# A change to a kernel

A Trainium2 kernel in Tile. Each change is traced through the code before it is run; then its result is given, and at the end why.

## The inputs

From the reference program:

~~~python
D_MODEL = 1024
BATCH = 1
SEQ = 512
DEPTH = 2
GRID_W = 64
CTX_LEN = 256
N_MIXERS = 3
N_MOD = 6
NORM_EPS = 1e-6
D_RNN = D_MODEL
RG_BLOCKS = 8
RG_BW = D_RNN // RG_BLOCKS
CONV_W = 4
RG_C = 8.0
HEAD_DIM = 128
N_Q_HEADS = D_MODEL // HEAD_DIM
N_KV_HEADS = 2
GQA_GROUP = N_Q_HEADS // N_KV_HEADS
Q_BLOCK = 128
ROPE_THETA = 10000.0
AXIS_DIM = HEAD_DIM // 2
N_FREQ = AXIS_DIM // 2
CHUNK = 128
D_CM = 2 * D_MODEL
CM_GROUPS = 8
CM_GW = D_CM // CM_GROUPS
N_GROUPS = 4
EXPERTS_PER_GROUP = 8
N_EXPERTS = N_GROUPS * EXPERTS_PER_GROUP
TOP_K = 2
D_EXPERT = 512
MOE_BLOCK = 128
kernel_name = "hybrid_rglru_gqa_gmlp_hmoe_prefix_dit"
~~~

The reference program's inputs, by name, type and shape:

~~~text
x: float32 [1, 512, 1024]
c: float32 [1, 1024]
ctx: float32 [1, 256, 1024]
c_ctx: float32 [1024]
ada_w: float32 [2, 1024, 6144]
ada_b: float32 [2, 6144]
norm_mix_g: float32 [2, 1024]
norm_ffn_g: float32 [2, 1024]
rg_w_in: float32 [1, 1024, 2048]
rg_conv_w: float32 [1, 4, 1024]
rg_conv_b: float32 [1, 1024]
rg_wa: float32 [1, 2, 8, 128, 128]
rg_ba: float32 [1, 2, 1024]
rg_wi: float32 [1, 2, 8, 128, 128]
rg_bi: float32 [1, 2, 1024]
rg_lambda: float32 [1, 2, 1024]
rg_w_out: float32 [1, 1024, 1024]
at_w_qkv: float32 [1, 1024, 1536]
at_q_g: float32 [1, 128]
at_k_g: float32 [1, 128]
at_w_o: float32 [1, 1024, 1024]
cm_w_in: float32 [0, 1024, 4096]
cm_ln_g: float32 [0, 2048]
cm_ln_b: float32 [0, 2048]
cm_w_s: float32 [0, 8, 128, 128]
cm_b_s: float32 [0, 8, 128]
cm_w_out: float32 [0, 2048, 1024]
moe_w_group: float32 [2, 1024, 4]
moe_b_group: float32 [2, 4]
moe_w_router: float32 [2, 1024, 4, 8]
moe_b_router: float32 [2, 4, 8]
moe_w_gate: float32 [2, 32, 1024, 512]
moe_w_up: float32 [2, 32, 1024, 512]
moe_w_down: float32 [2, 32, 512, 1024]
~~~

## The kernel

This version passes the check below. Parts that the changes do not touch are left out, as marked.

~~~python
from contextlib import ExitStack
import numpy as np
import concourse.bass as bass
import concourse.tile as tile
from concourse import mybir
from concourse.masks import make_identity
from concourse._compat import with_exitstack
F32 = mybir.dt.float32
FR = mybir.dt.float32r
BF = mybir.dt.bfloat16
I32 = mybir.dt.int32
AF = mybir.ActivationFunctionType
OP = mybir.AluOpType
AX = mybir.AxisListType
ET = mybir.EngineType
PSUM = bass.MemoryType.PSUM
DRAM = bass.MemoryType.DRAM
P = 128
D = 1024
KD = D // P
SEQ = 512
CTX = 256
TL = SEQ + 2 + CTX
C0 = SEQ + 2
NT0 = (SEQ + CTX) // P
NLAT = SEQ // P
EPS = 1e-6
GRID_W = 64
HD = 128
NEXP = 32
NG = 4
EPG = 8
DE = 512
SLOT = 64
# ... lines 35 to 37 left out
RE = (6, 8)
AT = 6
AT0 = 3
IDLE = 10
PLACE = 3
PICK = 10
# ... lines 44 to 50 stand in the diff
def plan(l):
    parts = [[(p[0] == "*", int(p.strip("*"))) for p in g.split("+")] for g in ORDER[l].split()]
    assert all(sum(m for _, m in g) == P for g in parts)
    f = len(FIXED[l])
# ... lines 55 to 60 stand in the diff
    for g in parts:
        b = []
        for star, m in g:
            if star:
                b.append((f, row, m))
                row += m
# ... lines 67 to 69 left out
            else:
                b.append((left[m].pop(0), 0, m))
        out.append(b)
    assert all(r < f for r, _, _ in out[0])
    return out, size
TOK0 = SEQ + CTX
MAXB = TOK0 // SLOT
class Stream:
# ... lines 78 to 91 left out
    def fill(self, limit=1000):
        while self.next < len(self.todo) and limit > 0 and (not self.hold or self.next < self.hold[0]):
            i = next((i for i in reversed(range(len(self.free))) if self.free[i] > 0 and self.next < self.pools[i][2]), None)
            if i is None:
# ... lines 96 to 103 left out
    def take(self):
        if not self.out:
            self.fill(1)
        t, i = self.out.pop(0)
        return t, i
    def done(self, i):
        self.free[i] += 1
        self.fill()
@with_exitstack
def hybrid_kernel(ctx: ExitStack, tc: tile.TileContext, A, out):
    nc = tc.nc
    ctx.enter_context(tc.manual_schedule())
    V, SC, PE, GP, SY = nc.vector, nc.scalar, nc.tensor, nc.gpsimd, nc.sync
# ... lines 117 to 133 left out
    def load_gu(t, l, e, c):
        w = (A["moe_w_gate"], A["moe_w_up"])[c % 2]
        k0 = c // 2 * 4
        src = w[l, e] if isinstance(e, int) else w[l, bass.ds(e, 1)].rearrange("o d f -> (o d) f")
        SY.dma_start(t.rearrange("p (k f) -> p k f", k=4), src.rearrange("(p k) f -> p k f", k=8)[:, k0:k0 + 4, :])
    def load_dn(t, l, e, c):
        w = A["moe_w_down"]
        src = w[l, e] if isinstance(e, int) else w[l, bass.ds(e, 1)].rearrange("o d f -> (o d) f")
        SY.dma_start(t.rearrange("p (k f) -> p k f", k=2),
                     src.rearrange("(p k) f -> p k f", k=4)[:, 2 * c:2 * c + 2, :])
    def load_dn_half(t, l, e, h):
        w = A["moe_w_down"]
        src = w[l, e] if isinstance(e, int) else w[l, bass.ds(e, 1)].rearrange("o d f -> (o d) f")
# ... lines 147 to 166 left out
    for i in range(4):
        if i:
            S.put(ada_loader(*ada_in_mix[i - 1], 4))
        S.put(cols_loader(A["rg_w_in"][0], D + i * 256, 256, 0, 8))
# ... lines 171 to 177 left out
    for c in range(4):
        S.put(cols_loader(A["rg_w_out"][0], 0, D, c * 2, 2))
# ... lines 180 to 182 left out
    for c, n in ((2, 3), (1, 4), (1, 1), (0, 4), (1, 3), (1, 1)):
        for _ in range(c):
            S.put(qkv.pop(0))
        for _ in range(n):
            S.put(adas.pop(0))
    for c in range(4):
        S.put(cols_loader(A["at_w_o"][0], 0, D, c * 2, 2))
    stream_moe(1)
    cp = ctx.enter_context(tc.tile_pool(name="cp", bufs=1, side="left"))
    dr = ctx.enter_context(tc.tile_pool(name="dr", bufs=1, space=DRAM))
# ... lines 193 to 199 left out
    xin = [yf[:, t * D:(t + 1) * D] for t in range(NT0)]
    for t in range(NT0):
        SC.dma_start(xin[t], A["x"][0, t * P:(t + 1) * P, :] if t < NLAT else A["ctx"][0, (t - NLAT) * P:(t - NLAT + 1) * P, :])
# ... lines 203 to 213 left out
    S.fill()
    ident = cp.tile([P, P], F32, name="ident")
    make_identity(nc, ident)
    iof = cp.tile([P, TOK0], F32, name="iof")
    GP.iota(iof, pattern=[[1, TOK0]], base=0, channel_multiplier=0, allow_small_or_imprecise_dtypes=True)
    bonus = cp.tile([P, 2, NEXP], F32, name="bonus")
    GP.memset(bonus, 0.0)
    for l in range(2):
        for i, e in enumerate(FIXED[l]):
            GP.memset(bonus[:, l, e:e + 1], 8192.0 / 2 ** i)
    caps = []
    for l in range(2):
        c_ = cp.tile([P, NEXP], F32, name=f"caps{l}")
        cap = plans[l][1]
        a = 0
        while a < NEXP:
# ... lines 230 to 232 left out
            GP.memset(c_[:, a:b], float(cap[a]))
            a = b
        caps.append(c_)
    rnk = cp.tile([P, EPG], F32, name="rnk")
    GP.iota(rnk, pattern=[[-1, EPG]], base=EPG, channel_multiplier=0, allow_small_or_imprecise_dtypes=True)
    pid = cp.tile([P, 1], F32, name="pid")
    GP.iota(pid, pattern=[[0, 1]], base=0, channel_multiplier=1, allow_small_or_imprecise_dtypes=True)
    ones = cp.tile([P, P], BF, name="ones")
    GP.memset(ones, 1.0)
    tri = cp.tile([P, P], BF, name="tri")
    V.tensor_scalar(tri, iof[:, 0:P], pid, None, op0=OP.is_gt)
    bonc = cp.tile([NEXP, 2], F32, name="bonc")
    V.memset(bonc, 0.0)
    bon1 = cp.tile([NEXP, 1], F32, name="bon1")
    for l in range(2):
        for i, e in enumerate(FIXED[l]):
            V.tensor_scalar(bon1, pid[0:NEXP], float(e), 8192.0 / 2 ** i, op0=OP.is_equal, op1=OP.mult)
            V.tensor_add(bonc[:, l:l + 1], bonc[:, l:l + 1], bon1)
    iofc = cp.tile([P, NEXP], F32, name="iofc")
# ... lines 252 to 257 stand in the diff
    modc = {}
    colc = {}
    csil = small[0:16, 2 * P:3 * P]
    SC.activation(csil, cin, AF.Tanh, scale=0.5)
    V.scalar_tensor_tensor(csil, csil, 1.0, cin, op0=OP.add, op1=OP.mult)
    V.tensor_scalar(csil, csil, 0.5, None, op0=OP.mult)
    cl = cp.tile([P, KD, 32], F32, name="cl")
    GP.memset(cl, 0.0)
    prc = cp.tile([P, 88], F32, name="prc")
# ... lines 267 to 286 left out
    def ada_end(l, u, ps, bt, gt, tr):
        row = bt
        V.tensor_add(row, ps, bt)
        if gt is not None:
            a, b = (64, 128) if u == 0 else (0, 64)
            V.scalar_tensor_tensor(row[a:b, :], row[a:b, :], 1.0, gt[a:b, :], op0=OP.add, op1=OP.mult)
        if u:
            d = dr.tile([P, 512], F32, name=f"modd{l}{u}")
            GP.dma_start(d, row)
            mod_dram[l, u] = d
        def columns():
            tp = tr()
            for c in range(4):
                PE.transpose(tp[:, c, :], row[:, c * P:(c + 1) * P], ident)
            kds = ((0, 1), (1,), (0,))[u]
            m = cp.tile([P, len(kds), 2, KD], F32, name=f"modc{l}{u}")
            (modc if u == 0 else colc)[l if u == 0 else (l, u)] = m
            src = tp.rearrange("p c (kd jj r) -> p kd r jj c", kd=2, jj=2, r=32)
            for i, kd in enumerate(kds):
                for s in range(2):
                    V.tensor_copy(m[:, i, s, :].rearrange("p (jj c) -> p jj c", jj=2), src[:, kd, s, :, :])
        return columns
    def bcast_row(dst, l, u, kd, s, eng):
        src = mod_dram[l, u].rearrange("(kd jj r) f -> kd r jj f", kd=2, jj=2)[kd, s]
        eng.dma_start(dst.rearrange("p (j f) -> p j f", j=2), src[None].broadcast_to([P, 2, 512]))
    def rstd_a(pool, ms, n, nm, dim, tag="rs_r"):
# ... lines 313 to 326 left out
    def norm_x(l, xt, xn, pool, jk):
        ms = pool.tile([P, NT0], F32, tag="nt_ms", name=f"ntms{l}")
        for t in range(NT0):
            SC.activation(jk[:, t * D:(t + 1) * D], xt[t], AF.Square, accum_out=ms[:, t:t + 1])
        r = rstd_of(pool, ms, NT0, f"n{l}", D)
        for t in range(NT0):
            if t % 2:
                SC.activation(xn[t], xt[t], AF.Identity, scale=r[:, t:t + 1])
            else:
                V.tensor_scalar(xn[t], xt[t], r[:, t:t + 1], None, op0=OP.mult)
    def turn(xn, z, k):
        for t in range(NT0):
            PE.transpose(z[t // NLAT][:, t % NLAT * P:(t % NLAT + 1) * P], xn[t][:, k * P:(k + 1) * P], ident)
# ... lines 340 to 353 left out
    mp = mps.enter_context(tc.tile_pool(name="mp", bufs=1, side="left"))
    zps = ExitStack()
    psz = zps.enter_context(tc.tile_pool(name="psz", bufs=3, space=PSUM))
    psa = zps.enter_context(tc.tile_pool(name="psa", bufs=1, space=PSUM))
# ... lines 358 to 388 left out
        return lambda: psa.tile([P, 4, P], F32, tag="tr", name=f"adat{nm}")
    with tc.tile_pool(name="pro", bufs=1, side="right") as pro:
        side00 = ada_side(0, 0, gpool=pro)
        S.fill()
        tp = psa.tile([P, 512], F32, tag="tr", name="csT")
# ... lines 394 to 396 left out
        zz = cp.tile([P, KD, 2], F32, name="zz")
# ... lines 398 to 408 left out
        def params():
            tp = psz.tile([P, 1024], F32, tag="z", name="prT")
# ... lines 411 to 506 left out
            hw.append(psp.tile([1, ns, 36], F32, tag="tr", name=f"hw{l}"))
# ... lines 508 to 514 left out
            ps = psp.tile([P, ns, 36], F32, tag="tr", name=f"hb{l}")
# ... lines 516 to 518 left out
    def rows_of(l, pool, s, u, kd, nm):
        t = pool.tile([P, D], F32, name=f"{nm}{l}{s}")
        bcast_row(t, l, u, kd, s, GP)
        return t
    class Pre:
        def __init__(self, l, rc, pool, psp, psz, lg, hfd, pj):
            self.l, self.pool, self.psp, self.psz, self.lg, self.hfd, self.pj = l, pool, psp, psz, lg, hfd, pj
            self.rwg, self.rbh = rc
            self.gates, self.G, self.H = [], [], []
            self.nt = NT0 if l == 0 else NLAT
            self.tm, self.ms, self.rs, self.r, self.hT, self.tz = {}, {}, {}, {}, {}, {}
            self.ls = pool.tile([P, self.nt, 36], F32, name=f"ls{l}")
        def stream(self, t):
            return 0 if t < NLAT else 1
        def gate(self, t):
            tm = self.pool.tile([P, D], F32, tag=("hf", "tm")[self.l], name=f"ptm{self.l}{t}", bufs=(3, 1)[self.l])
            o, g = self.pj.ps.pop(t), self.gates[self.stream(t)]
# ... lines 536 to 542 left out
        def add(self, t):
            V.tensor_add(xs[t], xs[t], self.tm[t])
        def square(self, t, g):
# ... lines 546 to 548 left out
            SC.activation(self.tm[t], xs[t], AF.Square, accum_out=self.ms[g][:, i:i + 1])
        def rstd_a(self, g):
            self.rs[g] = rstd_a(self.pool, self.ms[g], len(g), f"m{self.l}{g[0]}", D, f"rr{g[0]}")
        def rstd_b(self, g):
            r = rstd_b(*self.rs.pop(g))
            for i, t in enumerate(g):
                self.r[t] = r[:, i:i + 1]
        def norm(self, t, eng, q=GP):
            s = self.stream(t)
            hf = self.tm.pop(t)
            if self.l and t != 2:
                hf = self.pool.tile([P, D], F32, tag="hf", name=f"hf{self.l}{t}", bufs=2)
            V.scalar_tensor_tensor(hf, xs[t], self.r[t], self.G[s], op0=OP.mult, op1=OP.mult)
            eng.tensor_add(hf, hf, self.H[s])
            q.dma_start(self.hfd[t * P:(t + 1) * P, :], hf)
        def half(self, t, q):
            if q == 0:
                self.hT[t] = self.pool.tile([P, KD, P], F32, tag="hT", name=f"hT{self.l}{t}")
            tz = self.psp.tile([P, 4, P], F32, tag="tr", name=f"tz{self.l}{t}{q}")
            for k in range(4):
                PE.transpose(tz[:, k, :], xs[t][:, (4 * q + k) * P:(4 * q + k + 1) * P], ident)
            SC.activation(self.hT[t][:, 4 * q:4 * q + 4, :], tz, AF.Copy)
        def whole(self, t):
            self.hT[t] = self.pool.tile([P, KD, P], F32, tag="hT", name=f"hT{self.l}{t}")
            tz = self.psz.tile([P, KD, P], F32, tag="z", name=f"tz{self.l}{t}")
            for k in range(KD):
                PE.transpose(tz[:, k, :], xs[t][:, k * P:(k + 1) * P], ident)
            self.tz[t] = tz
        def copies(self, t, q):
            tz = self.tz[t][:, 4 * q:4 * q + 4, :]
            if q:
                SC.activation(self.hT[t][:, 4:8, :], tz, AF.Copy)
            else:
                V.tensor_copy(self.hT[t][:, 0:4, :], tz)
        def mm(self, t):
            hT = self.hT.pop(t)
            for k in range(KD):
                PE.matmul(self.lg[:, t, :], lhsT=hT[:, k, :], rhs=self.rwg[:, self.stream(t), k, :],
# ... lines 587 to 589 left out
    def first(pool, oh, val, mx, n, shape, nm):
        m2 = pool.tile(shape[:-1], F32, name=f"fm{nm}")
        desc = rnk[:, EPG - n:EPG]
        for _ in range(len(shape) - 2):
            desc = desc[:, None]
        V.tensor_tensor(oh, val, mx[..., None].broadcast_to(shape), op=OP.is_equal)
        V.tensor_tensor(oh, oh, desc.broadcast_to(shape), op=OP.mult)
        V.tensor_reduce(m2, oh, axis=AX.X, op=OP.max)
        V.tensor_tensor(oh, oh, m2[..., None].broadcast_to(shape), op=OP.is_equal)
    def columns(pool, tps, n, tid, w, nm):
        tp = pool.tile([P, 4, 5], F32, tag="tpc", name=f"tpc{nm}")
        V.tensor_copy(tp[:, 0:n, :], tps[:, 0:n, 0:5])
# ... lines 602 to 610 stand in the diff
        return quad(n - 1)[0] + 1
    def in_quad(q, n):
        return [j for j in range(n) if quad(j)[0] == q]
    class Tables:
        def __init__(self, l, nt, rp, hfd):
            self.l, self.nt, self.rp, self.xp, self.hfd = l, nt, rp, rp, hfd
            self.groups = plans[l][0]
            NQ = quads(len(self.groups))
            self.tn = rp.tile([P, NQ, 4], F32, name=f"tn{l}")
            self.wn = rp.tile([P, NQ, 4], F32, name=f"wn{l}")
# ... lines 621 to 632 stand in the diff
                a = 0
                for r, b, m in self.groups[j]:
                    e = r if q else FIXED[self.l][r]
                    GP.iota(ios[:, i, a:a + m], pattern=[[1, m]], base=e * CODE + b, channel_multiplier=0,
# ... lines 637 to 643 stand in the diff
            st = {}
            ohs = []
            def more():
                i = len(ohs)
                if i < 2 * nt:
                    oh = pool.tile([P, 512], BF, tag="oh", name=f"oh{l}{q}{i}", bufs=3)
                    V.tensor_scalar(oh[:, 0:n * P], self.ios[q][:, 0:n].rearrange("p j s -> p (j s)"),
                                    code[:, i // 2, i % 2:i % 2 + 1], None, op0=OP.is_equal)
                    ohs.append(oh)
            def one(i):
                if i == 0:
                    st["tb"] = tb_()
                more()
                PE.matmul(st["tb"][:, 0:n * P], lhsT=self.vals[:, i // 2, i % 2, :], rhs=ohs[i][:, 0:n * P],
# ... lines 658 to 665 stand in the diff
                for j in range(n):
                    PE.transpose(tp[:, j, 0:5], tbs[:, j * P:(j + 1) * P], ident[:5, :5])
                columns(pool, tp, n, self.tn[:, q, 0:n], self.wn[:, q, 0:n], f"{l}{q}")
                V.tensor_copy(self.ix[:, q, 0:n], self.tn[:, q, 0:n])
            def prepare():
                more()
                more()
# ... lines 673 to 681 stand in the diff
        el4 = ls[:, :, 4:36].rearrange("p t (g e) -> p t g e", g=NG)
        s2 = [P, nt]
        gm = pool.tile(s2, F32, name=f"gm{l}")
        V.tensor_reduce(gm, gl, axis=AX.X, op=OP.max)
        goh = pool.tile([P, nt, NG], F32, name=f"goh{l}")
        first(pool, goh, gl, gm, NG, [P, nt, NG], f"g{l}")
        ge = pool.tile([P, nt, NG], F32, name=f"gexp{l}")
        V.tensor_tensor(ge, gl, gm[..., None].broadcast_to([P, nt, NG]), op=OP.subtract)
        SC.activation(ge, ge, AF.Exp)
        gs = pool.tile(s2, F32, name=f"gs{l}")
        V.tensor_reduce(gs, ge, axis=AX.X, op=OP.add)
        em = pool.tile([P, nt, NG, EPG], F32, tag="em", name=f"em{l}")
        V.tensor_tensor(em, el4, goh[..., None].broadcast_to([P, nt, NG, EPG]), op=OP.mult)
        el = pool.tile([P, nt, EPG], F32, name=f"el{l}")
        V.tensor_reduce(el, em.rearrange("p t g e -> p t e g"), axis=AX.X, op=OP.add)
# ... lines 697 to 701 left out
        V.tensor_reduce(m1, el, axis=AX.X, op=OP.max)
        first(pool, o1, el, m1, EPG, s3, f"a{l}")
        V.scalar_tensor_tensor(el, o1, -3.0e38, el, op0=OP.mult, op1=OP.add)
        V.tensor_reduce(m2, el, axis=AX.X, op=OP.max)
        first(pool, o2, el, m2, EPG, s3, f"b{l}")
        E = [pool.tile([P, nt, NG, EPG], F32, name=f"E{i}{l}") for i in range(2)]
        for i, o in enumerate((o1, o2)):
# ... lines 709 to 728 left out
        vals = tabs.vals
# ... lines 730 to 735 left out
        p1 = pool.tile([NEXP, NEXP], F32, name=f"p1{l}")
        pcs = pool.tile([NEXP, 1], F32, name=f"pcs{l}")
        cs = pool.tile([1, NEXP], F32, name=f"cs{l}")
        cb_ = pool.tile([P, NEXP], F32, name=f"cbase{l}")
        perm[l] = rp.tile([1, NEXP], I32, name=f"permi{l}")
# ... lines 741 to 746 stand in the diff
            def one(i):
                ef[i] = pool.tile([P, nt, NG, EPG], F32, tag="em", name=f"ef{nm}{i}{l}").rearrange("p t g e -> p t (g e)")
                V.tensor_mul(ef[i], E[i].rearrange("p t g e -> p t (g e)"), rb2)
            return [lambda: V.tensor_tensor(rb2, rk, base[:, None, :].broadcast_to([P, nt, NEXP]), op=OP.add)] + [
                g for i in range(2) for g in (lambda i=i: one(i), lambda i=i: V.tensor_reduce(code[:, :, i], ef[i], axis=AX.X, op=OP.add))]
        weights = [lambda: V.scalar_tensor_tensor(den, e2, 1.0, gs, op0=OP.add, op1=OP.mult),
                   lambda: V.reciprocal(w[:, :, 0], den),
                   lambda: V.tensor_mul(w[:, :, 1], w[:, :, 0], e2),
                   lambda: V.tensor_copy(vals[:, :, :, 2], w),
                   lambda: V.tensor_sub(w, w, vals[:, :, :, 2]),
                   lambda: V.tensor_copy(vals[:, :, :, 3], w),
                   lambda: V.tensor_sub(w, w, vals[:, :, :, 3]),
                   lambda: V.tensor_copy(vals[:, :, :, 4], w)]
        def sums_of_pairs():
            ps["p"] = psp.tile([P, 2, NEXP], F32, tag="tr", name=f"pcol{l}")
            PE.matmul(ps["p"][0:NEXP, 0, 0:1], lhsT=gtb, rhs=ones[0:NEXP, 0:1], start=True, stop=True)
            PE.matmul(ps["p"][:, 1, :], lhsT=ones[0:NEXP, :], rhs=gtb, start=True, stop=True)
        def permuted():
            pm_ = psp.tile([1, 2, NEXP], F32, tag="tr", name=f"perm{l}")
# ... lines 766 to 768 left out
        SC.activation(key, cn, AF.Copy)
        SC.activation(ccs, cc, AF.Copy)
# ... lines 771 to 776 left out
        for c in codes(tabs.first, iofc, "f"):
            c()
            weights.pop(0)()
        def pairs():
            sums_of_pairs()
            SC.activation(pcs, ps["p"][0:NEXP, 0, 0:1], AF.Copy)
            SC.activation(cb_, ps["p"][:, 1, :], AF.Copy, scale=float(CODE))
            GP.tensor_scalar(p1, iof[0:NEXP, 0:NEXP], pcs, None, op0=OP.is_equal)
        def known():
# ... lines 786 to 792 stand in the diff
            step()
            while weights:
                weights.pop(0)()
            at.get(i, idle)()
        tabs.fetch(0)
        nbf = pool.tile([P, D], F32, tag="hT", name=f"nbf{l}")[0:1, 0:NEXP * MAXB].rearrange("p (e b) -> p e b", e=NEXP)
        V.tensor_tensor(nbf, cs[:, :, None].broadcast_to([1, NEXP, MAXB]),
                        nbt[:, None, :].broadcast_to([1, NEXP, MAXB]), op=OP.is_gt)
        V.tensor_reduce(cs, nbf, axis=AX.X, op=OP.add)
        V.tensor_copy(nb[:, 0:NEXP], cs)
        V.tensor_reduce(nba, cs, axis=AX.X, op=OP.add)
        V.tensor_copy(nb[:, NEXP:], nba)
        return nb
    def moe(l, nt, tabs, nb, rp, hfd, early, leave, each=lambda t, h: None):
        T = nt * P
        code, vals, tn, wn = tabs.code, tabs.vals, tabs.tn, tabs.wn
        groups = plans[l][0]
        NP_ = len(groups)
        def gates(ep):
            gf = [ep.tile([P, D], F32, name=f"gf{l}{s_}") for s_ in range(2 if l == 0 else 1)]
            for s_, g in enumerate(gf):
                bcast_row(g, l, 2, 1, s_, GP)
            return gf
        def make(ep, pm):
            def rows_T(X, n, nm, bufs, later=None):
                XT = ep.tile([P, KD, n], F32, tag="XT", name=f"XT{nm}", bufs=bufs)
                def half(hf):
                    xt = pm.tile([P, 4, n], F32, tag="ht", name=f"xt{nm}{hf}")
                    for k in range(4):
                        PE.transpose(xt[:, k, :], X[0:n, 4 * hf + k::8], ident[0:n, 0:n])
                    if hf:
                        V.tensor_copy(XT[:, 4:8, :], xt)
                    else:
                        SC.activation(XT[:, 0:4, :], xt, AF.Copy)
                half(0)
                if later is None:
                    half(1)
                else:
                    later.insert(1, lambda: half(1))
                return XT
            def ffn(XT, blocks, nm, filler, done, by_half=False):
                n = blocks[-1][0] + blocks[-1][1]
                unit = SLOT // 2 if any(m % SLOT for _, m, _ in blocks) else P
                def pieces(a, m):
                    return [(b, min(unit, a + m - b)) for b in range(a, a + m, unit)]
                def steps(c0, nc_, parts, lhs, out, last, full):
                    for c in range(nc_):
                        ws = [use(c0 + c) for _, _, use in blocks]
                        for i, (k, g, at_) in enumerate(parts(c)):
                            for (a, m, _), (w, _) in zip(blocks, ws):
                                for a, m in pieces(a, m):
                                    at = {} if m == P else {"tile_position": (0, a)}
                                    PE.matmul(out[g][a:a + m], lhsT=lhs[:, k, a:a + m], rhs=w[:, at_:at_ + 512],
                                              start=(k == 0), stop=(k == last), **at)
                            if i == 3:
                                for _, end in ws:
                                    end()
                            if k == last:
                                full[g]()
                            filler()
                gu_parts = lambda c: [(c // 2 * 4 + kk, c % 2, kk * 512) for kk in range(4)]
                def dn_parts(c):
                    order = ((0, 0), (0, 1), (1, 0), (1, 1)) if c == 0 else ((0, 0), (1, 0), (0, 1), (1, 1))
                    return [(2 * c + kk, g, kk * D + g * 512) for kk, g in order]
                G = [pm.tile([P, 512], F32, tag="gu", name=f"G{nm}{g}", bufs=2) for g in range(2)]
# ... lines 858 to 863 left out
                steps(0, 4, gu_parts, XT, G, 7,
                      (first_half, lambda: V.scalar_tensor_tensor(h_[0:n], t[0:n], 0.5, u, op0=OP.mult, op1=OP.mult)))
                filler(True)
                hp_ = pm.tile([P, 4, P], F32, tag="ht", name=f"hp{nm}")
# ... lines 868 to 870 left out
                SC.activation(hs[:, :, 0:n], hp_[:, :, 0:n], AF.Copy)
                filler(True)
                Y = [pm.tile([P, 512], F32, tag="yy", name=f"Y{nm}{h}", bufs=2) for h in range(2)]
# ... lines 874 to 891 left out
                steps(4, 2, dn_parts, hs, Y, 3, [lambda h=h: done(h, Y[h]) for h in range(2)])
            def gate_of(gf, tid, nm):
# ... lines 894 to 896 left out
                g = ep.tile([P, D], F32, tag="gs", name=f"gs{nm}")
                V.tensor_scalar(m, tid, float(SEQ), None, op0=OP.is_ge)
                V.scalar_tensor_tensor(g, gf[1], m, gf[0], op0=OP.mult, op1=OP.add)
                return g
            def weigh(h, Y, w, g, n, yh_, yl_, nm):
                yt = ep.tile([P, 512], F32, tag=("ft", "fh")[h], name=f"yt{nm}")
                V.scalar_tensor_tensor(yt[0:n], Y[0:n], w[0:n], g[0:n], op0=OP.mult, op1=OP.mult)
                SC.activation(yh_[0:n], yt[0:n], AF.Copy)
                return lambda: V.tensor_sub(yl_[0:n], yt[0:n], yh_[0:n].bitcast(F32))
            def combine(t, h, C, yh_, yl_, n, nm):
                cm = pm.tile([P, 512], F32, tag="cm", name=f"cm{nm}{t}{h}", bufs=2)
                for i, y in enumerate((yh_, yl_)):
                    PE.matmul(cm, lhsT=C[0:n, t * P:(t + 1) * P], rhs=y[0:n], start=(i == 0), stop=(i == 1))
                a = xs[t][:, h * 512:(h + 1) * 512]
# ... lines 911 to 913 left out
        ep = es.enter_context(tc.tile_pool(name=f"ep{l}", bufs=1, side="right"))
        pm = es.enter_context(tc.tile_pool(name=f"pm{l}", bufs=1, space=PSUM))
        rows_T, ffn, gate_of, weigh, combine = make(ep, pm)
        NQ = quads(NP_)
        ringB = es.enter_context(tc.tile_pool(name=f"ringB{l}", bufs=RB[l], side="right"))
        S.add_pool(ringB, RB[l], f"rb{l}", until=S.mark[l])
        S.hold.pop(0)
        S.fill()
        tabs.rows(1, ep)
        fill, sums = [], []
# ... lines 924 to 931 stand in the diff
            for j, blocks in enumerate(groups[:keep]):
                a = j * P
                for r, b, m in blocks:
                    for u, v in enumerate((r * CODE + b, r * CODE + b + m, a - r * CODE - b)):
                        GP.memset(ends[:, u, n:n + 1], float(v))
                    a += m
# ... lines 938 to 948 stand in the diff
                V.tensor_reduce(inside[:, 1, u], c, axis=AX.X, op=OP.add)
# ... lines 950 to 966 stand in the diff
        def filler(gap=False):
            if gap:
                n = 2
                slots[1] -= 1
            else:
# ... lines 972 to 974 left out
                n = 2 * -(-max(len(fill) - 2 * slots[1], 0) // max(slots[0] + 2, 2))
            for _ in range(min(n, len(fill))):
                fill.pop(0)()
        def drain():
            while fill:
                fill.pop(0)()
        held = {}
        def user(r, j):
            def use(c):
                while (r, c) not in held:
                    held[chunks[l].pop(0)] = S.take()
                return held[r, c][0], (lambda: S.done(held.pop((r, c))[1])) if last_use[r] == j else (lambda: None)
            return use
        last_use = {}
        for j, blocks in enumerate(groups):
            for r, _, _ in blocks:
                last_use[r] = j
        for j, blocks in enumerate(groups):
# ... lines 993 to 995 left out
                gs.append(gate_of(gf, tn[:, q, i:i + 1], f"{l}_{j}"))
            idle = lambda: None
            if j:
                fill[:0] = [gated, idle]
            if j + 1 < NP_:
                def nxt(j=j):
                    XTs[j + 1] = rows_T(tabs.X.pop(j + 1), P, f"{l}p{j + 1}", 2, fill)
                    if 0 < j < NP_ - 2:
                        fill.insert(1, lambda: tabs.fetch(j + 2))
                if j:
# ... lines 1006 to 1012 stand in the diff
                more = []
            elif q and q + 1 < NQ:
# ... lines 1015 to 1021 stand in the diff
                more = more[n:]
            XT = XTs[j]
            C = []
            def places(j=j, q=q, i=i, C=C):
                C.append(ep.tile([P, T], FR, tag="C", name=f"C{l}_{j}"))
                V.tensor_scalar(C[0], iof[:, 0:T], tn[:, q, i:i + 1], None, op0=OP.is_equal)
            if j >= keep:
                fill.insert(min(len(fill), 3 + 2 * nt), places)
            if keep and j == PLACE:
                fill += place_steps()
            if keep and j > PICK:
                todo = [c for c in range(2 * nt) if PICK + 1 + c // 3 == j]
                at_ = max(len(fill) // 3, 4)
                for u, c in reversed(list(enumerate(todo))):
                    fill.insert(min(at_ * (u + 1), len(fill)), lambda c=c: picked_up(c))
                    fill.insert(min(at_ * u, len(fill)), lambda c=c: pick(c))
# ... lines 1038 to 1045 left out
            def add(t, h, C=C, ys=ys, j=j, end=end):
                combine(t, h, C[0], ys[2 * h], ys[2 * h + 1], P, f"{l}p{j}_")
                sums.pop()
                if end:
                    each(t, h)
            def done(h, Y, j=j, q=q, i=i, ys=ys, gs=gs, rest=rest, add=add, end=end):
                if j < keep:
                    while sums:
                        fill.pop(0)()
# ... lines 1055 to 1057 left out
                    SC.dma_start(kept[j * P:(j + 1) * P, c], yt)
                    return
                while sums and not (end and h):
                    fill.pop(0)()
# ... lines 1062 to 1064 left out
                if end:
                    while len(fill) > 1:
                        fill.pop(0)()
                    rest.pop()()
                    drain()
                    sums.extend(range(nt))
                    fill.extend([lambda t=t: add(t, h) for t in range(nt)])
# ... lines 1072 to 1075 left out
            if j == 0:
                tabs.fetch(2)
            if not end and j >= keep:
                sums += range(2 * nt)
                fill += [lambda t=t, h=h, add=add: add(t, h) for t in range(nt) for h in range(2)]
# ... lines 1081 to 1086 left out
        with tc.If(va > 0, preferred_fallthrough_block=False):
            with ExitStack() as fs:
                ep = fs.enter_context(tc.tile_pool(name=f"fp{l}", bufs=1, side="right"))
                pm = fs.enter_context(tc.tile_pool(name=f"fm{l}", bufs=1, space=PSUM))
                rows_T, ffn, gate_of, weigh, combine = make(ep, pm)
# ... lines 1092 to 1095 left out
                V.scalar_tensor_tensor(first_row, iof[:, 0:NEXP], float(CODE), caps[l], op0=OP.mult, op1=OP.add)
                co = ep.tile([P, nt, 2], F32, name=f"co{l}")
                with tc.For_i(0, NEXP, 1) as i:
                    V.tensor_scalar(co, code, first_row[:, bass.ds(i, 1)], None, op0=OP.subtract)
                    n = nc.values_load(nb[0:1, bass.ds(i, 1)], min_val=0, max_val=MAXB,
                                       skip_runtime_bounds_check_because="a count of blocks of a layer's tokens")
                    with tc.For_i(0, n, 1):
                        e = nc.values_load(perm[l][0:1, bass.ds(i, 1)], engines=[ET.SP], min_val=0, max_val=NEXP - 1,
# ... lines 1104 to 1109 left out
                        tb = pm.tile([5, SLOT], F32, tag="ht", name=f"ftb{l}")
                        for t in range(nt):
                            for c in range(2):
                                oh = ep.tile([P, SLOT], BF, tag="foh", name=f"foh{l}{t}{c}")
                                V.tensor_scalar(oh, iof[:, 0:SLOT], co[:, t, c:c + 1], None, op0=OP.is_equal)
# ... lines 1115 to 1121 stand in the diff
                        w = ep.tile([P, 1], F32, name=f"fwt{l}")
                        columns(ep, tp, 1, tid, w, f"f{l}")
# ... lines 1124 to 1130 stand in the diff
                        V.tensor_scalar(C, iof[:, 0:T], tid, None, op0=OP.is_equal)
                        def done(h, Y):
                            ya = ep.tile([P, 512], FR, name=f"fya{l}{h}")
                            yb = ep.tile([P, 512], FR, name=f"fyb{l}{h}")
                            weigh(h, Y, w, g[:, h * 512:(h + 1) * 512], SLOT, ya, yb, f"f{l}{h}")()
                            for t in range(nt):
                                combine(t, h, C, ya, yb, SLOT, f"f{l}")
                        ffn(XT, [(0, SLOT, lambda c: (ch[c], lambda: None))], f"f{l}", lambda gap=False: None, done)
                        V.tensor_scalar(co, co, float(-SLOT), None, op0=OP.add)
# ... lines 1140 to 1145 left out
    def y_split(k):
        a, b = k * TOK0, (k + 1) * TOK0
        m = min(b, (a // 2048 + 1) * 2048)
        for u, v in ((a, m), (m, b)):
            if u < v:
                src = yt_[:, k, u - a:v - a]
                V.tensor_copy(y_at(0, u, v), src)
                V.tensor_sub(y_at(1, u, v), src, y_at(0, u, v).bitcast(F32))
    if True:
# ... lines 1155 to 1158 left out
        def scans(n, xc, ge, tr, ti, av):
            hs = []
            def one(d):
                a, bb = av[d], tr[d]
# ... lines 1163 to 1173 left out
            return [lambda: one(0), lambda: one(1), lambda: (V if n == KD - 1 else GP).tensor_add(hs[0], hs[0], hs[1]),
                    lambda: V.tensor_mul(yt_[:, n, :], ge, hs[0])]
# ... lines 1176 to 1186 left out
        for n in range(KD):
# ... lines 1188 to 1198 left out
            SC.activation(cb[:, 2:TL + 2], zx[:, 0:TL], AF.Copy)
# ... lines 1200 to 1218 left out
            ge = mp.tile([P, SEQ + CTX], F32, tag="ge", name=f"ge{n}", bufs=2)
# ... lines 1220 to 1239 left out
            tr, ti = [], []
# ... lines 1241 to 1295 left out
    xp = ctx.enter_context(tc.tile_pool(name="xp", bufs=1, side="left"))
    rp0 = ExitStack()
    rp = rp0.enter_context(tc.tile_pool(name="rp0", bufs=1, side="left"))
    xs = [(xp if t < NLAT else rp).tile([P, D], F32, name=f"xs{t}") for t in range(NT0)]
# ... lines 1300 to 1318 left out
    tabs = Tables(0, NT0, rp, hfd0)
# ... lines 1320 to 1411 left out
    with tc.tile_pool(name="ap", bufs=1, side="right") as ap, tc.tile_pool(name="pq", bufs=1, space=PSUM) as pq:
        tabs = {}
        for nm, src in (("c", A["rope_c"]), ("s", A["rope_s"])):
            tabs[nm] = ap.tile([P, NLAT, HD], F32, tag="qr", name=f"rope{nm}", bufs=2)
            GP.dma_start(tabs[nm], src)
        rope = {}
        for nm, g in (("q", A["at_q_g"]), ("k", A["at_k_g"])):
# ... lines 1419 to 1465 left out
        rp = rp1.enter_context(tc.tile_pool(name="rp1", bufs=1, side="left"))
# ... lines 1467 to 1541 left out
        for _ in range(3):
# ... lines 1543 to 1545 left out
        for _ in range(2):
# ... lines 1547 to 1561 left out
        for _ in range(4):
# ... lines 1563 to 1593 left out
    with tc.tile_pool(name="sp", bufs=1, side="right") as sp_, tc.tile_pool(name="ps", bufs=1, space=PSUM) as pss:
# ... lines 1595 to 1661 left out
        steps = []
        for i in range(-1, n + 3):
            ready = [] if steps else sorted(pv)
            if i >= 3 and (i - 3) % 4 == 3:
                assert not steps
                steps = attend(i - 3)
# ... lines 1668 to 1691 left out
    with ExitStack() as ph:
        wp = ph.enter_context(tc.tile_pool(name="wp1", bufs=1, side="right"))
        psz = ph.enter_context(tc.tile_pool(name="psz1", bufs=3, space=PSUM))
        psa = ph.enter_context(tc.tile_pool(name="psa1", bufs=1, space=PSUM))
# ... lines 1696 to 1702 left out
        tabs = Tables(1, NLAT, rp, hfd1)
        tabs.rows(0, wp)
        pj.start(range(3))
        pj.ps[3] = [psa.tile([P, 512], F32, tag=tag, name=f"o13{tag}") for tag in ("tr", "ada")]
# ... lines 1707 to 1743 left out
        tabs.xp = rp1.enter_context(tc.tile_pool(name="rx1", bufs=1, side="left"))
# ... lines 1745 to 1766 left out
def consts():
    rows = SEQ // GRID_W
# ... lines 1769 to 1796 left out
~~~

## The check

Each version is built for the chip and then run in the instruction-level simulator with its race detector on. The run must end, and the outputs must be finite and agree with the reference within bounds. A version can fail by a data race, a semaphore race, a deadlock, NaN or inf, wrong values, a read of memory that it has not written, or a refusal by the build. The simulator fills memory that was never written with NaN and refuses most reads of bytes that still belong to an earlier tile. Tile gives a tile its slot at its first write; tiles of one tag take their slots in the order in which the code first writes them, while other ready work may be reordered; a deadlock over slots is found when the kernel is built.

## Change 1, to the kernel above

~~~diff
--- before.py
+++ after.py
@@ -44,7 +44,7 @@
 AT1 = 6
 ORDER = (
     "64+64 64+64 64+64 64+64 128 64+64 *128 *32+96 96+32 128 96+32 96+32 64+64 64+64 64+64 32+32+32+32 64+64",
-    "64+64 32+96 96+32 64+64 96+32 64+64 32+32+32+32 128 96+32 64+64 64+32+32 96+32 32+32+32+32 64+64",
+    "64+64 32+96 96+32 64+64 96+32 64+64 32+32+32+32 128 96+32 64+64 64+32+32 96+32 64+32+32 64+64",
 )
 FIXED = ((0, 1, 2), (0, 2, 3))
 KEEP = (9, 0)
@@ -55,6 +55,7 @@
     new = [m for g in parts for star, m in g if not star]
     stars = [m for g in parts for star, m in g if star]
     size = new[:f] + ([sum(stars)] if stars else []) + sorted(new[f:], reverse=True)
+    size += [0] * (NEXP - len(size))
     assert len(size) == NEXP and max(size[f:]) == size[f]
     left = {h: [r for r in range(f + bool(stars), NEXP) if size[r] == h] for h in set(size)}
     out, n, row = [], 0, 0
@@ -252,6 +253,10 @@
     V.tensor_scalar(iofc, iof[:, 0:NEXP], float(CODE), None, op0=OP.mult)
     pid16 = cp.tile([NEXP, 1], BF, name="pid16")
     V.tensor_copy(pid16, pid[0:NEXP])
+    ntc = cp.tile([5, 2], F32, name="ntc")
+    V.memset(ntc, 0.0)
+    for l, n in enumerate((NT0, NLAT)):
+        V.memset(ntc[0:1, l:l + 1], float(n))
     nbt = cp.tile([1, MAXB], F32, name="nbt")
     GP.iota(nbt, pattern=[[SLOT, MAXB]], base=0, channel_multiplier=0, allow_small_or_imprecise_dtypes=True)
     mod_dram = {}
@@ -602,9 +607,9 @@
         V.scalar_tensor_tensor(tid, tp[:, 0:n, 0], float(P), tp[:, 0:n, 1], op0=OP.mult, op1=OP.add)
         V.tensor_add(w, tp[:, 0:n, 2], tp[:, 0:n, 3])
         V.tensor_add(w, w, tp[:, 0:n, 4])
-    def gather(X, n, idx, hfd):
-        GP.indirect_dma_start(out=X[0:n, :], out_offset=None, in_=hfd,
-                              in_offset=bass.IndirectOffsetOnAxis(ap=idx, axis=0))
+    def gather(X, n, idx, src, rows):
+        GP.indirect_dma_start(out=X[0:n, :], out_offset=None, in_=src,
+                              in_offset=bass.IndirectOffsetOnAxis(ap=idx, axis=0), bounds_check=rows * 1000, oob_is_err=False)
     def quad(j):
         return divmod(j + 3, 4) if j else (0, 0)
     def quads(n):
@@ -621,12 +626,13 @@
             self.ix = rp.tile([P, NQ, 4], I32, name=f"ix{l}")
             self.vals = rp.tile([P, nt, 2, 5], BF, name=f"vals{l}")
             for t in range(nt):
-                GP.memset(self.vals[:, t, :, 0:1], float(t))
+                GP.memset(self.vals[:, t, :, 0:1], float(t - nt))
             V.tensor_copy(self.vals[:, :, :, 1].rearrange("p t c -> p (t c)"), pid.broadcast_to([P, nt * 2]))
             self.code = rp.tile([P, nt, 2], F32, name=f"code{l}")
             self.first = rp.tile([P, nt, 2], F32, name=f"first{l}")
             self.X = {}
             self.ios = {}
+            self.rows_ = None
         def rows(self, q, pool):
             ios = pool.tile([P, len(in_quad(q, len(self.groups))) if q == 0 else 4, P], F32, tag="ios", name=f"ios{self.l}{q}")
             for i, j in enumerate(in_quad(q, len(self.groups))):
@@ -637,7 +643,7 @@
                             allow_small_or_imprecise_dtypes=True)
                     a += m
             self.ios[q] = ios
-        def steps(self, q, pool, tb_, tp_, tag, extra=()):
+        def steps(self, q, pool, tb_, tp_, tbs_, extra=()):
             l, nt = self.l, self.nt
             n = len(in_quad(q, len(self.groups)))
             code = self.first if q == 0 else self.code
@@ -658,8 +664,8 @@
                           start=(i == 0), stop=(i == 2 * nt - 1))
             def end():
                 tb = st["tb"][:, 0:n * P]
-                tbs = pool.tile([P, D if tag == "hT" or KEEP[l] else 512], F32, tag=tag, name=f"tbs{l}{q}")[0:5, 0:n * P]
-                SC.activation(tbs, tb, AF.Copy)
+                tbs = tbs_(f"tbs{l}{q}")[0:5, 0:n * P]
+                SC.activation(tbs, tb, AF.Identity, bias=ntc[:, l:l + 1])
                 for f in extra:
                     f()
                 tp = tp_()
@@ -673,9 +679,14 @@
             return [prepare] + [lambda i=i: one(i) for i in range(2 * nt)] + [end]
         def fetch(self, j):
             q, i = quad(j)
-            X = self.xp.tile([P, D], F32, tag="X", name=f"X{self.l}_{j}")
-            gather(X, P, self.ix[:, q, i:i + 1], self.hfd)
+            X = self.place()
+            gather(X, P, self.ix[:, q, i:i + 1], self.hfd, self.nt * P)
             self.X[j] = X
+        def place(self):
+            if self.rows_ is None:
+                self.rows_ = self.xp.tile([P, D], F32, tag="X", name=f"X{self.l}")
+                GP.memset(self.rows_, 0.0)
+            return self.rows_
     def routing(l, nt, pre, rp, pool, psp, psz_, tabs):
         ls = pre.ls
         gl = ls[:, :, 0:4]
@@ -741,6 +752,7 @@
         nb = rp.tile([1, NEXP + 1], I32, name=f"nb{l}")
         nba = pool.tile([1, 1], F32, name=f"nba{l}")
         ps = {}
+        tabs.place()
         def codes(code, base, nm):
             rb2 = pool.tile([P, nt, NEXP], F32, tag="rb2", name=f"rb{nm}{l}")
             ef = {}
@@ -786,7 +798,8 @@
             V.tensor_copy(perm[l], ps["m"][:, 0, :])
             V.tensor_sub(cs, ps["m"][:, 1, :], caps[l][0:1, :])
         table = tabs.steps(0, pool, lambda: psz_.tile([P, 1024], F32, tag="z", name=f"tb{l}0")[0:5, 0:512],
-                           lambda: psp.tile([P, 4, P], F32, tag="tr", name=f"tp{l}0"), "hT", codes(tabs.code, cb_, "c"))
+                           lambda: psp.tile([P, 4, P], F32, tag="tr", name=f"tp{l}0"),
+                           lambda nm: pool.tile([P, D], F32, tag="hT", name=nm), codes(tabs.code, cb_, "c"))
         idle = lambda: None
         at = {3: pairs, 5: permuted, 7: known}
         for i, step in enumerate(table):
@@ -924,8 +937,9 @@
         keep = KEEP[l]
         if keep:
             none = keep * P
-            kept = dr.tile([none + 1, D], F32, name=f"kept{l}")
-            GP.dma_start(kept[none:none + 1].rearrange("o (p f) -> (o p) f", p=P), zz[:, 0:4, :].rearrange("p a b -> p (a b)"))
+            kept = dr.tile([none, D], F32, name=f"kept{l}")
+            got = ep.tile([P, D], F32, name=f"got{l}")
+            GP.memset(got, 0.0)
             nb_ = sum(len(blocks) for blocks in groups[:keep])
             ends = ep.tile([P, 3, nb_], F32, name=f"ends{l}")
             n = 0
@@ -938,11 +952,13 @@
                     n += 1
             inside = ep.tile([P, 2, 2, nt * 2], F32, name=f"inside{l}")
             place = ep.tile([P, nt * 2], I32, name=f"place{l}")
+        def tbs_(nm):
+            return got if keep else ep.tile([P, 512], F32, tag="tbs", name=nm)
         def place_steps():
             cf = code.rearrange("p t c -> p (t c)")
             sh = [P, nt * 2, nb_]
             def ge(u):
-                c = ep.tile([P, D], F32, tag="tbs", name=f"ge{l}{u}")[:, 0:nt * 2 * nb_].rearrange("p (c s) -> p c s", s=nb_)
+                c = got[:, 0:nt * 2 * nb_].rearrange("p (c s) -> p c s", s=nb_)
                 V.tensor_tensor(c, cf[:, :, None].broadcast_to(sh), ends[:, u, None, :].broadcast_to(sh), op=OP.is_ge)
                 V.tensor_reduce(inside[:, 0, u], c, axis=AX.X, op=OP.add)
                 V.tensor_tensor(c, c, ends[:, 2, None, :].broadcast_to(sh), op=OP.mult)
@@ -950,17 +966,15 @@
             def last():
                 d = inside[:, :, 0]
                 V.tensor_sub(d, d, inside[:, :, 1])
-                a = inside[:, 0, 0]
-                V.scalar_tensor_tensor(a, cf, float(-none), a, op0=OP.add, op1=OP.mult)
+                a = inside[:, 0, 1]
+                V.scalar_tensor_tensor(a, cf, float(-none), inside[:, 0, 0], op0=OP.add, op1=OP.mult)
                 V.scalar_tensor_tensor(place, a, float(none), inside[:, 1, 0], op0=OP.add, op1=OP.add)
             return [lambda: ge(0), lambda: ge(1), last]
-        picked = {}
         def pick(i):
-            picked[i] = ep.tile([P, D], F32, tag="tbs", name=f"pick{l}{i}")
-            gather(picked[i], P, place[:, i:i + 1], kept)
+            gather(got, P, place[:, i:i + 1], kept, none)
         def picked_up(i):
             t = i // 2
-            V.tensor_add(xs[t], xs[t], picked.pop(i))
+            V.scalar_tensor_tensor(xs[t], got, inside[:, 0, 0, i:i + 1], xs[t], op0=OP.mult, op1=OP.add)
         XTs = {0: rows_T(tabs.X.pop(0), P, f"{l}p0", 2, fill)}
         gf = gates(ep)
         slots = [1, 0]
@@ -1006,7 +1020,7 @@
                     fill.insert(min(len(fill), AT), nxt)
             if j == 0:
                 more = tabs.steps(1, ep, lambda: pm.tile([5, 512], F32, tag="tb", name=f"tb{l}1"),
-                                  lambda: pm.tile([P, 4, P], F32, tag="ht", name=f"tp{l}1"), "tbs")
+                                  lambda: pm.tile([P, 4, P], F32, tag="ht", name=f"tp{l}1"), tbs_)
                 if l == 0:
                     more.append(lambda: V.tensor_sub(gf[1], gf[1], gf[0]))
                 fill += more + [lambda: tabs.fetch(1), gated] + [idle] * IDLE + [nxt]
@@ -1015,7 +1029,7 @@
                 if i == 0:
                     tabs.rows(q + 1, ep)
                     more = tabs.steps(q + 1, ep, lambda q=q: pm.tile([5, 512], F32, tag="tb", name=f"tb{l}{q + 1}"),
-                                      lambda q=q: pm.tile([P, 4, P], F32, tag="ht", name=f"tp{l}{q + 1}"), "tbs")
+                                      lambda q=q: pm.tile([P, 4, P], F32, tag="ht", name=f"tp{l}{q + 1}"), tbs_)
                     fill.insert(AT + 3, more.pop(0))
                 n = len(more) // 2 if i == 0 else len(more)
                 fill += more[:n]
@@ -1115,7 +1129,7 @@
                                 PE.matmul(tb, lhsT=vals[:, t, c, :], rhs=oh, start=(t == 0 and c == 0), stop=(t == nt - 1 and c == 1))
                         tbs = ep.tile([5, P], F32, name=f"ftbs{l}")
                         V.memset(tbs, 0.0)
-                        V.tensor_copy(tbs[:, 0:SLOT], tb)
+                        SC.activation(tbs[:, 0:SLOT], tb, AF.Identity, bias=ntc[:, l:l + 1])
                         tp = pm.tile([P, 1, 8], F32, tag="ht", name=f"ftp{l}")
                         PE.transpose(tp[:, 0, 0:5], tbs, ident[:5, :5])
                         tid = ep.tile([P, 1], F32, name=f"ftid{l}")
@@ -1124,7 +1138,8 @@
                         i2 = ep.tile([P, 1], I32, name=f"fix{l}")
                         V.tensor_copy(i2, tid)
                         X = ep.tile([P, D], F32, name=f"fX{l}")
-                        gather(X, SLOT, i2[0:SLOT, 0:1], hfd)
+                        V.memset(X, 0.0)
+                        gather(X, SLOT, i2[0:SLOT, 0:1], hfd, T)
                         XT = rows_T(X, SLOT, f"f{l}", 1)
                         g = gate_of(gf, tid, f"f{l}")
                         C = ep.tile([P, T], FR, tag="fC", name=f"fC{l}")
~~~

### Trace

1. Hunks in order.
   - `ORDER[1]`: group 12 goes from four 32-row blocks to `64+32+32`.
   - `plan`: `size` is padded with zeros.
   - New constant `ntc` [5,2] in `cp`.
   - `gather`: new arguments `src, rows`; adds `bounds_check=rows * 1000, oob_is_err=False`.
   - `Tables.__init__`: `vals[...,0]` holds `t - nt`; adds `rows_`.
   - `steps`: takes `tbs_`; the PSUM copy becomes `AF.Identity` with bias `ntc`.
   - `fetch`/`place`: one permanent tile X per layer, zeroed once, in place of a new tile of tag "X" per group.
   - `routing`: calls `tabs.place()` and passes a new `tbs_`.
   - `moe`: `kept` shrinks from `none + 1` to `none` rows; new tile `got` replaces the "tbs" tiles, the `ge` scratch and `picked`; `last` and `picked_up` use a mask.
   - Fallback: bias on the table, memset of X, bounded gather.

2. Plan of layer 1. Block counts per group were 2,2,2,2,2,2,4,1,2,2,3,2,4,2 = 32; group 12 now gives 3, so 31. One zero is appended to `size` and `len(size) == NEXP` holds. `FIXED[1]` has three entries, so `size[:3]` = 64, 64, 32; `size[3]` = 128 is the maximum of the rest. `left` is keyed by size and each non-zero size has as many ranks as blocks. Rank 31 has capacity 0, and its tokens count through `V.tensor_sub(cs, ps["m"][:, 1, :], caps[l][0:1, :])` into the fallback. Group 10 already has the form 64+32+32. The body of `stream_moe` is left out, so whether it streams weights for rank 31 cannot be read. The printed part closes.

3. `ntc` and the bias. `V.memset(ntc, 0.0)` fills all five rows, then row 0 gets 6 and 4. The value rows t−nt run from −6 to −1, exact in BF. A filled slot gives t−nt+nt = t in row 0; rows 1 to 4 get bias 0. The bias is a [5,1] SBUF pointer operand, which the Trainium skill says an ACTIVATE accepts. Partitions 0..4 agree with the PSUM input. Filled slots are right.

4. Empty slots. An empty slot has an all-zero column in the one-hot product, so row 0 is 0 + nt and the partition row is 0. `columns` computes tid = nt·128 + 0: 768 for layer 0, 512 for layer 1. `C` compares `iof[:, 0:T]` (0..T−1) with T, so no token receives that row. Before, an empty slot had tid 0, a legal row. Now the index goes into `ix` as 768, one past the last token row. The safety of the gather therefore rests on its bound.

5. The bound for `fetch`. `gather(X, P, self.ix[:, q, i:i + 1], self.hfd, self.nt * P)` gives rows = 768, and the bound is 768·1000 = 768000. Is 768 caught? As a row index on axis 0, 768 is far below 768000, so the element is not dropped and the row is fetched. `hfd` is written by `hfd[t * P:(t + 1) * P, :]` for t = 0..5, rows 0..767. Its allocation is left out, but no printed line writes row 768. If it has exactly 768 rows, the access is past its end; if it has more, that row has no printed writer. Could the bound count elements instead? Then row 768 begins at 786432 and is dropped, but so would rows from 751 upward (751·1024 = 769024), which are real tokens. Neither reading is correct.

6. Do empty slots occur? Layer 0 has 17 groups of 128 = 2176 slots against 768·2 = 1536 choices. At least 640 slots are empty in any routing, so index 768 reaches a gather in every run.

7. The bound for `kept`, whose size is printed. KEEP[0] = 9, none = 1152, `kept = dr.tile([none, D], ...)` has rows 0..1151. In `last`, count and offset differences land in `inside[:, 0, 0]` and `inside[:, 1, 0]`; `a` = (cf − none)·count in `inside[:, 0, 1]`. For a choice in no kept range, count = 0, offset = 0, place = 0 + 1152 + 0 = 1152. `gather(got, P, place[:, i:i + 1], kept, none)` sets the bound 1152000, so 1152 passes it and names the row after the end. The old row `none`, zeroed from `zz`, is removed. Kept groups hold at most 1152 of the 1536 choices, so at least 384 choices point there. `picked_up` multiplies by 0, but that happens after the access, and 0 times NaN is still NaN. This is an out-of-bounds read fully visible in the diff.

8. Mask and scratch in `got`. `inside[:, 0, 0]` is left intact because `a` moved to `inside[:, 0, 1]`, whose old value has been consumed by the subtraction. It is F32 [P,1], legal as a scalar. `ge` overwrites `got`, each closure ending before the next begins. The picks are inserted in reverse, and `up1` at 2a lies before `pick2` at 2a, so each pick is consumed before the next. The last table, q = 4, is built during j = 9 and 10, before picks begin at j = 11. Stale bytes left by the table are finite and masked. `GP.memset(got, 0.0)` covers the first use.

9. Permanent X. `nxt` runs `rows_T(tabs.X.pop(j + 1), ..., fill)`, which does `half(0)` now and `later.insert(1, lambda: half(1))`. Then, for 0 < j < NP_−2, `fill.insert(1, lambda: tabs.fetch(j + 2))`. With a list [a, b, ...] the result is [a, fetch, half(1), b, ...]. So the fetch is traced before `half(1)`. Did this matter before? The old fetch wrote a different tile, and its slot waited for all accessors of the earlier one. Now both are the same tile, so Tile orders `half(1)` after the fetch as a read after write. For example at j = 1, `half(1)` of group 2 would transpose columns with rows of group 3. The order is harmless only where `fill` is empty after `nxt`; at j = 1 table steps, `places` and the like normally remain. This is a second fault, giving finite wrong activations.

10. Fallback gather. X is zeroed before it, `tbs` past SLOT stays 0, and the rows used are 0..63. Its bound T·1000 has the same defect as step 5 when the branch runs.

11. Ranking. The overwritten X of step 9 shows only when outputs are compared. The out-of-range index occurs during the run: `fetch` of layer 0 with 768 at the first group that has an empty slot, and at the latest the `kept` gather with 1152. Both conditions follow from counts, on every schedule. The forecast is that the simulator stops at an indirect gather reading past the end of its DRAM source, with wrong values as the alternative should it tolerate that read.

Verdict before the run: it reads memory that it has not written, or goes out of bounds (chance of passing: 4 in 100).

### Result

The version read memory that it had not written, or went out of bounds.

~~~text
IndexError: indirect indices [768] address outside the 786432-element indirect tensor and the bounds check lets them through
~~~

## Trying a fix

Step 5 found it: index 768 is layer 0's empty slot, 786432 elements are 768 rows of 1024, and `rows * 1000` admits 768. One `rows - 1` in `gather` also cures step 7's 1152 and step 10. Step 9's refetch must follow `half(1)`; `drain()` likewise guards `fetch(2)`.

~~~diff
--- before.py
+++ after.py
@@ -610,5 +610,5 @@
     def gather(X, n, idx, src, rows):
         GP.indirect_dma_start(out=X[0:n, :], out_offset=None, in_=src,
-                              in_offset=bass.IndirectOffsetOnAxis(ap=idx, axis=0), bounds_check=rows * 1000, oob_is_err=False)
+                              in_offset=bass.IndirectOffsetOnAxis(ap=idx, axis=0), bounds_check=rows - 1, oob_is_err=False)
     def quad(j):
         return divmod(j + 3, 4) if j else (0, 0)
@@ -1016,5 +1016,5 @@
                     XTs[j + 1] = rows_T(tabs.X.pop(j + 1), P, f"{l}p{j + 1}", 2, fill)
                     if 0 < j < NP_ - 2:
-                        fill.insert(1, lambda: tabs.fetch(j + 2))
+                        fill.insert(2, lambda: tabs.fetch(j + 2))
                 if j:
                     fill.insert(min(len(fill), AT), nxt)
@@ -1089,4 +1089,5 @@
             drain()
             if j == 0:
+                drain()
                 tabs.fetch(2)
             if not end and j >= keep:
~~~

The message shows that the bound is compared with row indices, so 767, 511 and 1151 should admit every real row and drop the sentinel, leaving finite old rows that zero masks remove. Insertion at 2 puts the fetch behind `half(1)` for any length of `fill`. The main risk is a bound that excludes its own value, which would drop each last row; left-out code, such as the streaming for rank 31, is a smaller one. Passing is likely. Chance of passing: 77 in 100.

The patched version passed the check.

The run confirms the limit `rows - 1` and speaks against the feared loss of each last row. The patch cures the out-of-range read; it was not run on a chip. The move to `fill.insert(2, ...)` was not tested alone. "`drain()` likewise guards `fetch(2)`" is not so: the context of the patch shows a `drain()` on the line before `if j == 0:`. That call has already emptied `fill` and guards `fetch(2)`, so the added call does nothing.

## Why change 1 failed

The deciding rule comes from the message: an index that the bounds check lets through must lie inside the source, and the limit is compared with row indices, so it has to be the last valid row. Before the change an empty slot named row 0, and the row `none` of `kept` existed and was zeroed; both were inside their sources. Chip (not run): the code would read bytes behind `hfd`, and the printed code does not settle their contents, so harm is unclear.

The trace in hindsight. The forecast was right. Steps 4 to 6 decided it and hold. Step 1 is too broad about `got`: with `KEEP[1]` = 0, layer 1 makes no `got` and keeps its "tbs" tiles. Step 5 left the size of `hfd` open because its allocation is left out; the message settles it, and settles that the limit counts rows. Step 7's index into `kept` is the same fault at another source; the failing run did not report it. Step 9's second fault is shown by no run, but follows from the printed lines: in the patched version `fill.insert(2, ...)` gives [a, half(1), fetch, b], so `half(1)` reads X before the next fetch. In the first kernel, `fetch` made a new tile each time, whose slot waited for the uses of the earlier one, and this protected the old order.

To carry over. When an index is set one past its source so that the gather's bounds check drops them, compute that index and check that the limit is the last valid row, `rows - 1`, for each source. When per-group tiles become one tile, recheck the order of queued reads and the next fetch.
